# A change to a kernel

A Trainium2 kernel in Tile. Each change is traced through the code before it is run; then its result is given, and at the end why.

## The inputs

From the reference program:

~~~python
D_MODEL = 1024
BATCH = 1
SEQ = 512
DEPTH = 1
DEC_BATCH = 8
DEC_SEQ = 8
PAST_LEN = 4096
PAGE_SIZE = 128
SSM_INNER = D_MODEL
SSM_HEAD_DIM = 64
SSM_HEADS = SSM_INNER // SSM_HEAD_DIM
SSM_GROUPS = 2
SSM_STATE = 128
SSM_CONV = 4
SSM_CHUNK = 64
SSM_CONV_DIM = SSM_INNER + 2 * SSM_GROUPS * SSM_STATE
ML_HEADS = 4
ML_V_DIM = D_MODEL // ML_HEADS
ML_QK_DIM = ML_V_DIM // 2
ML_INNER = ML_HEADS * ML_V_DIM
ML_QK_WIDTH = ML_HEADS * ML_QK_DIM
ML_CHUNK = 64
MIX_WIDTH = SSM_INNER + ML_INNER
IN_WIDTH = SSM_INNER + SSM_CONV_DIM + SSM_HEADS + 2 * ML_QK_WIDTH + ML_INNER + 2 * ML_HEADS + ML_INNER
N_MEM = 256
X_HEADS = 4
X_HEAD_DIM = D_MODEL // X_HEADS
X_WIDTH = X_HEADS * X_HEAD_DIM
FFN_HIDDEN = ((8 * D_MODEL + 3 * 256 - 1) // (3 * 256)) * 256
EPS = 1e-6
kernel_name = 'hymba_ssd_mlstm_memxattn_step'
~~~

The reference program's inputs, by name, type and shape:

~~~text
x_prompt: float32 [1, 512, 1024]
x_sample: float32 [8, 8, 1024]
mem_prompt: float32 [1, 256, 1024]
state_ssm: float32 [1, 8, 16, 64, 128]
state_conv: float32 [1, 8, 3, 1536]
state_mlstm_c: float32 [1, 8, 4, 128, 256]
state_mlstm_n: float32 [1, 8, 4, 128]
state_mlstm_m: float32 [1, 8, 4]
cache_mem_k: float32 [1, 8, 256, 4, 256]
cache_mem_v: float32 [1, 8, 256, 4, 256]
g_pre_mix: float32 [1, 1024]
w_in: float32 [1, 1024, 5656]
conv_w: float32 [1, 4, 1536]
conv_b: float32 [1, 1536]
dt_bias: float32 [1, 16]
a_log: float32 [1, 16]
d_skip: float32 [1, 16]
g_ssm_out: float32 [1, 1024]
b_igate: float32 [1, 4]
b_fgate: float32 [1, 4]
g_mlstm_out: float32 [1, 1024]
w_out: float32 [1, 2048, 1024]
g_post_mix: float32 [1, 1024]
g_mem: float32 [1, 1024]
w_mem_k: float32 [1, 1024, 1024]
w_mem_v: float32 [1, 1024, 1024]
g_pre_x: float32 [1, 1024]
w_xq: float32 [1, 1024, 1024]
w_xo: float32 [1, 1024, 1024]
g_post_x: float32 [1, 1024]
g_pre_ffn: float32 [1, 1024]
w_gate: float32 [1, 1024, 2816]
w_up: float32 [1, 1024, 2816]
w_down: float32 [1, 2816, 1024]
g_post_ffn: float32 [1, 1024]
~~~

## The kernel

This version passes the check below. Parts that the changes do not touch are left out, as marked.

~~~python
from contextlib import ExitStack
import ml_dtypes
import numpy as np
import concourse.bacc as bacc
import concourse.bass as bass
import concourse.tile as tile
from concourse import mybir
from concourse.bass_utils import run_bass_kernel_spmd
F32 = mybir.dt.float32
F32R = mybir.dt.float32r
BF16 = mybir.dt.bfloat16
AF = mybir.ActivationFunctionType
ALU = mybir.AluOpType
AX = mybir.AxisListType
PSUM = bass.MemoryType.PSUM
P = 128
T = 576
TP = 512
TS = 64
NB = 8
KT = 8
EPS = 1e-6
NEG = -1e30
CHUNKS = [(0, 128), (128, 128), (256, 128), (384, 128), (512, 64)]
HALVES = [(0, 256), (256, 320)]
HCHUNKS = [CHUNKS[:2], CHUNKS[2:]]
EHALVES = [(0, 288), (288, 288)]
ECHUNKS = [[(0, 128), (128, 128), (160, 128)], [(288, 128), (416, 128), (448, 128)]]
NFFN = 22
CB = 603
CS = 515
# ... lines 32 to 41 left out
NPAR = _n
# ... lines 43 to 71 left out
def _const16():
    c = np.zeros((P, NC16), np.float32)
    s = {k: c[:, a:b] for k, (a, b) in _c16.items()}
    s["identb"][:] = np.eye(P)
    i = np.arange(P)
    s["maskp"][:] = np.where(i[:, None] <= i[None, :], 0.0, NEG)
    j = np.arange(TS)
    s["masks"][:TS] = np.where((j[:, None] // 8 == j[None, :] // 8) & (j[:, None] <= j[None, :]), 0.0, NEG)
    for k in (0, 32, 64):
        for h in range(16):
            s["sel"][k + h, h] = 1.0
    return c.astype(ml_dtypes.bfloat16)
def _rmask():
    m = np.ones((36, T), np.float32)
    m[:, [0, 128, 256, 384]] = 0.0
    m[:, 512::8] = 0.0
    return m
CUT = 512
CCUT = 128
NWARM = 24
NSS = 5
NWX = 3
TCOPT = dict(schedule_with_timeline_sim=True)
def build(nc, tc, ctx, I, O):
    V, A, G, S, TE = nc.vector, nc.scalar, nc.gpsimd, nc.sync, nc.tensor
    mm = TE.matmul
    cp = ctx.enter_context(tc.tile_pool(name="const", bufs=1))
    wp = ctx.enter_context(tc.tile_pool(name="weights", bufs=1))
    big = ctx.enter_context(tc.tile_pool(name="big", bufs=1))
    pg = ctx.enter_context(tc.tile_pool(name="pg", bufs=3, space=PSUM))
    pa = ctx.enter_context(tc.tile_pool(name="pa", bufs=3, space=PSUM))
    spb = ExitStack()
    pb = spb.enter_context(tc.tile_pool(name="pb", bufs=2, space=PSUM))
    pn = []
    dr = ctx.enter_context(tc.tile_pool(name="dr", bufs=1, space=bass.MemoryType.DRAM))
    def SL(slot, name, dt=F32, shape=(P, KT, T)):
        return big.tile(list(shape), dt, name=name, tag="s%d" % slot, bufs=1)
    def GP(name="g"):
        return pg.tile([P, 512], F32, name=name, tag="g")
    def MP(name="m"):
        return pa.tile([P, 512], F32, name=name, tag="a")
    def BP(name="b"):
        return pb.tile([P, 512], F32, name=name, tag="b")
    def B0(name):
        return pn[0].tile([P, 512], F32, name=name, tag="n0")
    def B1(name):
        return pn[0].tile([P, 512], F32, name=name, tag="n1")
    c32 = cp.tile([P, NC32], F32, name="c32")
    c16 = cp.tile([P, NC16], BF16, name="c16")
    par = cp.tile([P, NPAR], F32, name="par")
    def C32(k):
        a, b = _c32[k]
        return c32[:, a:b]
    def C16(k):
        a, b = _c16[k]
        return c16[:, a:b]
    def PAR(k, j=None, w=1):
        a, b = _cols[k]
        return par[:, a:b] if j is None else par[:, a + j:a + j + w]
    ident, identb, sel, ones = C32("ident"), C16("identb"), C16("sel"), C32("ones")
    loads = []
    def split_w(src, n=1024, cut=CUT, acc=False, pool=None, to=None, raw=None):
        if raw is None:
            raw = wp.tile([P, 1024], F32, name="raw", tag="raw", bufs=2)
        loads.append(S.dma_start(raw[:, :n], src))
        if to:
            split(*to, raw[:, :n])
            return to
        hi, lo = [(pool or wp).tile([P, 1024], F32R, name=k, tag=k, bufs=NWX if pool else 3) for k in ("whi", "wlo")]
        A.copy(hi[:, :n], raw[:, :n])
        for e, a, b in ((V, 0, cut), (G, cut, n)):
            if b > a and e is G and acc:
                A.activation(lo[:, a:b], hi[:, a:b].bitcast(F32), AF.Copy, scale=-1.0)
                G.dma_start(lo[:, a:b], src[:, a:b], accum_op=ALU.add)
            elif b > a:
                e.tensor_tensor(lo[:, a:b], raw[:, a:b], hi[:, a:b].bitcast(F32), op=ALU.subtract)
        return hi, lo
    def split(hi, lo, src, eng=None):
        A.copy(hi, src)
        (eng or V).tensor_tensor(lo, src, hi.bitcast(F32), op=ALU.subtract)
    def gemm(ps, units, xh, xl, t0, n, k0=0, k1=None, order=None):
        tiles = [(hi[:, j * P:(j + 1) * P], lo[:, j * P:(j + 1) * P]) for hi, lo, nk in units for j in range(nk)]
        order = order or range(len(tiles))
        for i, k in list(enumerate(order))[k0:k1]:
            (wh, wl), ah, al = tiles[k], xh(k, t0, n), xl(k, t0, n)
            mm(ps, wh, ah, start=i == 0, stop=False)
            mm(ps, wh, al, start=False, stop=False)
            m = mm(ps, wl, ah, start=False, stop=i == len(tiles) - 1)
        return m
    def gemm2(units, xh, xl, evac, name, halves=(0, 1), alloc=None, order=None, parts=HALVES):
        for i in halves:
            t0, n = parts[i]
            ps = (alloc or GP)(name)[:, :n]
            m = gemm(ps, units, xh, xl, t0, n, order=order)
            evac(t0, n, ps)
        return m
    def act(t):
        return lambda k, t0, n: t[:, k, t0:t0 + n]
    pows, ssq_mm, rops, rows = [], [], [], []
    def rstd_cols(ssq, chunks, name, d=1024.0, alloc=None):
        nch = len(chunks)
        ps = (alloc or BP)("ps_ss")
        for j in range(nch):
            for i, t_ in enumerate(ssq):
                ssq_mm.append(mm(ps[:, j:j + 1], t_[:, chunks[j][0]:chunks[j][0] + P], ones, start=i == 0,
                                 stop=i == len(ssq) - 1, skip_group_check=True))
        return newton(ps[:, :nch], [P, nch], name, d)
    def newton(src, shape, name, d):
        v = cp.tile(shape, F32, name=name + "_v", tag="nt_v", bufs=2)
        y = cp.tile(shape, F32, name=name + "_y", tag="nt_y", bufs=2)
        a = cp.tile(shape, F32, name=name + "_a", tag="nt_a", bufs=2)
        r = cp.tile(shape, F32, name=name + "_r")
        w = shape[1]
        V.tensor_scalar(v, src, 1.0 / d, EPS, op0=ALU.mult, op1=ALU.add)
        pows.append(G.tensor_tensor(y, v, C32("nhalf")[:shape[0], :w], op=ALU.pow))
        V.tensor_tensor(a, y, y, op=ALU.mult)
        V.scalar_tensor_tensor(a, a, -0.5, v, op0=ALU.mult, op1=ALU.mult)
        rops.append(V.scalar_tensor_tensor(r, a, 1.5, y, op0=ALU.add, op1=ALU.mult))
        return r
    def rstd_rows(rc, chunks, out, alloc=None):
        for c0 in range(0, len(chunks), 3):
            part = chunks[c0:c0 + 3]
            b = part[0][0]
            w = part[-1][0] + part[-1][1] - b
            ps = (alloc or BP)("ps_rb")
            for j, (t0, n) in enumerate(part):
                rows.append(TE.transpose(ps[:, t0 - b:t0 - b + n], rc[:n, c0 + j:c0 + j + 1].to_broadcast([n, P]),
                                         ident[:n, :n]))
            A.copy(out[:, b:b + w], ps[:, :w])
        return ps
    def new_ssq(pool, name, w=640):
        s = pool.tile([P, w], F32, name=name, tag="ssq", bufs=2)
        return s
    def add_sq(pool, ssq, src, j, w=T, eng=None, t0=0, q=None):
        if j == 0:
            A.activation(ssq[:, t0:t0 + w], src, AF.Square)
        else:
            if q is None:
                q = pool.tile([P, T if w > 320 else 320], F32, name="sq", tag="sq", bufs=2)
            a = A.activation(q[:, :w], src, AF.Square)
            return a, (eng or V).tensor_tensor(ssq[:, t0:t0 + w], ssq[:, t0:t0 + w], q[:, :w], op=ALU.add)
    def load_mem(hl, raw):
        for k in range(KT):
            A.activation(hl[:, 0, k, :], raw[:, k, :], AF.Copy, scale=PAR("g_mem", k))
            V.scalar_tensor_tensor(hl[:, 1, k, :], raw[:, k, :], PAR("g_mem", k), hl[:, 0, k, :].bitcast(F32),
                                   op0=ALU.mult, op1=ALU.subtract)
    stv = ExitStack()
    ml = stv.enter_context(tc.tile_pool(name="ml", bufs=1, reuse_waits="tile"))
    CT = ml.tile([P, 5, 104], F32, name="CT")
    cumst = ml.tile([80, T], BF16, name="cumst")
    sxst = ml.tile([68, T], BF16, name="sxst")
    mrow = ml.tile([4, TS], F32, name="mrow")
    ncum = ml.tile([P, 4, 16], F32, name="ncum")
    wend = ml.tile([P, 5, 16], F32, name="wend")
    decp = ml.tile([P, 4, 16], F32, name="decp")
    wendm = ml.tile([P, 5, 4], F32, name="wendm")
    scalem = ml.tile([P, 4, 4], F32, name="scalem")
    expnm = ml.tile([P, 4, 4], F32, name="expnm")
# ... lines 230 to 233 left out
    U, UL = act(uh), act(ul)
    rxb = ml.tile([P, T], F32, name="rxb")
    wz = ml.tile([P, 256], BF16, name="wz")
# ... lines 237 to 241 left out
    wi = [[wp.tile([P, 1024], F32R, name=k, tag=k, bufs=3) for k in ("whi", "wlo")] for _ in range(2)]
    raws = [wp.tile([P, 1024], F32, name="raw", tag="raw", bufs=2) for _ in range(2)]
# ... lines 244 to 270 left out
    sp = st.enter_context(tc.tile_pool(name="startp", bufs=1, reuse_waits="tile"))
    ssqx = sp.tile([P, 640], F32, name="ssqx")
# ... lines 273 to 294 left out
    def in_tile(i, evac, cut=CUT):
        if i < 5:
            for (t0, n), ps in zip(HALVES, ps0[i - 1]):
                if ps is None:
                    ps = GP("ps_in")[:, :n]
                    with tc.issue_after(rows[-1].ins):
                        gemm(ps, [(*w3, KT)], U, UL, t0, n)
                evac(t0, n, xs[:, 5 + i, t0:t0 + n] if i < 3 else ps)
        else:
            with tc.issue_after(pows[0].ins), tc.issue_after(rops[0].ins):
                w = split_w(I["win"][i], cut=cut, acc=True)
            gemm2([(*w, KT)], U, UL, evac, "ps_in")
    vts = ml.tile([P, 4, 258], F32, name="vts")
    ghalf = ml.tile([P, KT], F32, name="ghalf")
    V.tensor_scalar(ghalf, PAR("g_ml"), 0.5, None, op0=ALU.mult)
    stb = ExitStack()
    bcp = stb.enter_context(tc.tile_pool(name="bcp", bufs=1, reuse_waits="tile"))
    bc = bcp.tile([P, 4, T], F32, name="bc")
    cdup = bcp.tile([16, 2, TS], F32, name="cdup")
    stgp = ExitStack()
    gp_ = stgp.enter_context(tc.tile_pool(name="gates", bufs=1, reuse_waits="tile"))
    xg = gp_.tile([68, T], F32, name="xg", tag="xg")
    gb = cp.tile([P, 1], F32, name="gb")
    mcol = cp.tile([P, 1], F32, name="mcol")
# ... lines 319 to 337 left out
    cv = st.enter_context(tc.tile_pool(name="conv", bufs=1, reuse_waits="tile"))
    convo = cv.tile([P, 12, 27], F32, name="convo")
    cst = cv.tile([P, 12, NB, 3], F32, name="cst")
    S.dma_start(cst, I["convst"])
    def conv_tile(j, dst):
        cb = cv.tile([P, 604], F32, name="cb", tag="cb", bufs=2)
# ... lines 344 to 346 left out
        def ev(t0, n, ps):
            V.tensor_tensor(cb[:, 3 + t0:259 + t0], ps[:, 0:256], rxb[:, t0:t0 + 256], op=ALU.mult)
            if t0:
                V.tensor_tensor(sm[:, :, 3:11], ps[:, 256:320].rearrange("p (b t) -> p b t", t=8),
                                rxb[:, TP:T].rearrange("p (b t) -> p b t", t=8), op=ALU.mult)
# ... lines 352 to 355 left out
        ac = cv.tile([P, 604], F32, name="ac", tag="ac", bufs=2)
# ... lines 357 to 364 left out
    def qk_tile(j):
        in_tile(13 + j, lambda t0, n, ps: V.scalar_tensor_tensor(
            qk[:, j, t0:t0 + n], ps, float(P ** -0.5) if j < 4 else 1.0, rxb[:, t0:t0 + n], op0=ALU.mult, op1=ALU.mult))
# ... lines 368 to 376 left out
    def row(name, n=68, dt=F32, tag=None):
        return gp_.tile([n, T], dt, name=name, tag=tag or name)
# ... lines 379 to 469 left out
    sd = st.enter_context(tc.tile_pool(name="ssd", bufs=1, reuse_waits="tile"))
    maskp4 = C16("maskp").unsqueeze(1).to_broadcast([P, 4, P])
    states = []
    def ssd_prompt(g):
# ... lines 474 to 477 left out
        btok = sd.tile([P, 4, P], F32, name="btok", tag="btok")
# ... lines 479 to 483 left out
        cbs = sd.tile([P, 512], F32, name="cbs", tag="cbs")
        A.copy(cbs, ps)
        xdt, hs = [], [None]
        for c in range(4):
# ... lines 488 to 490 left out
            xd = sd.tile([P, 8, 64], F32, name="xdt", tag="xdt", bufs=4)
# ... lines 492 to 494 left out
            xe = sd.tile([P, 8, 64], F32, name="xe", tag="xe", bufs=1)
# ... lines 496 to 498 left out
            h = sd.tile([P, 8, 64], F32, name="hs", tag="hs", bufs=4)
# ... lines 500 to 507 left out
        for j in range(4):
# ... lines 509 to 511 left out
            for k in range(2):
# ... lines 513 to 515 left out
                lm = ml.tile([P, 512], F32, name="lm", tag="tmp", bufs=2)
# ... lines 517 to 530 left out
            ec = sd.tile([P, 384], F32, name="ec", tag="ec", bufs=1)
# ... lines 532 to 541 left out
    def stacks(pool, a, b, hb, nb=1):
        r, o = slice(32 * hb, 32 * hb + 32), slice(32 - 32 * hb, 64 - 32 * hb)
        l = slice(64, 96)
        sa_ = pool.tile([96, a.shape[-1]], F32R, name="sta", tag="sta", bufs=nb)
        sb_ = pool.tile([96, b.shape[-1]], F32R, name="stb", tag="stb", bufs=nb)
        A.copy(sa_[r, :], a[r, :])
        A.copy(sa_[o, :], a[r, :])
        V.tensor_tensor(sa_[l, :], a[r, :], sa_[r, :].bitcast(F32), op=ALU.subtract)
        A.copy(sb_[r, :], b[r, :])
        V.tensor_tensor(sb_[o, :], b[r, :], sb_[r, :].bitcast(F32), op=ALU.subtract)
        A.copy(sb_[l, :], b[r, :])
        return sa_, sb_
    st2 = ExitStack()
    sd = st2.enter_context(tc.tile_pool(name="ssds", bufs=1, side="right", reuse_waits="tile"))
    masks8 = C16("masks")[:TS, :].unsqueeze(1).to_broadcast([TS, 8, TS])
    xdts = sd.tile([TS, 16, 64], F32, name="xdts", tag="t4", bufs=3)
    xes = sd.tile([TS, 16, 64], F32, name="xes", tag="t4", bufs=3)
    btk = sd.tile([TS, 2, P], F32, name="btk")
# ... lines 560 to 571 left out
    cpad = sd.tile([P, 2, NB, 32], F32, name="cpad")
# ... lines 573 to 579 left out
    decs = sd.tile([P, 16, NB], F32, name="decs")
    psi = BP("ps_yis")
    for g in range(2):
# ... lines 583 to 588 left out
        lm = sd.tile([TS, 8, TS], F32, name="lms", tag="ts", bufs=1)
        V.tensor_tensor(lm, pb3[:TS], CT[:TS, 4, 8 * g:8 * g + 8].unsqueeze(2).to_broadcast([TS, 8, TS]), op=ALU.subtract)
        G.tensor_tensor(lm, lm, masks8, op=ALU.add)
# ... lines 592 to 599 left out
    yds = sd.tile([P, 8, TS], F32, name="yds", tag="ts", bufs=1)
# ... lines 601 to 604 left out
    ecg = sd.tile([P, 8], F32, name="ecg")
# ... lines 606 to 609 left out
    for b in range(4):
        hns = [sd.tile([P, 16, 64], F32, name="h0", tag="t4", bufs=3) for _ in range(2)]
# ... lines 612 to 619 left out
        for hb in range(2):
            bb, hn, (bst, xst) = 4 * hb + b, hns[hb], hbs[hb]
            bm = sd.tile([96, 256], F32R, name="bm", tag="bm", bufs=1)
# ... lines 623 to 630 left out
    yin = sd.tile([P, 8, 64], F32, name="yin", tag="ts", bufs=1)
# ... lines 632 to 641 left out
    zp = stv.enter_context(tc.tile_pool(name="zp", bufs=1, reuse_waits="tile"))
# ... lines 643 to 649 left out
    def gemm_tok(src, xh_, xl_, chunks, evac, acc=False, units=None):
        units = units or [split_w(src[:, i, :], acc=acc) for i in range(2)]
        for c0 in range(0, len(chunks), 2):
            ps = GP("ps_v")
            for c, (t0, n) in enumerate(chunks[c0:c0 + 2]):
# ... lines 655 to 671 left out
    def v_evac(h):
        def ev(c, ps):
            if c < 4:
                for i in range(2):
                    A.activation(vt4[:, c + i, h, 0:256], ps[:, 256 * i:256 * i + 256], AF.Copy, scale=rx[:, c + i:c + i + 1])
            else:
                A.copy(vts[:TS, h, 0:256], ps[TS:P, 0:256])
                V.tensor_tensor(vts[:TS, h, 0:256], vts[:TS, h, 0:256], ps[:TS, 0:256], op=ALU.add)
                A.activation(vts[:TS, h, 0:256], vts[:TS, h, 0:256], AF.Copy, scale=rx[:TS, 4:5])
        return ev
# ... lines 682 to 684 left out
    mp_ = st.enter_context(tc.tile_pool(name="mlp", bufs=1, reuse_waits="tile"))
    def head_norm(num, ex, n4, pool, name):
        ss = pool.tile([P, n4], F32, name="hn_ss", tag="hn_ss", bufs=2)
        jk = pool.tile([P, 256], F32, name="hn_jk", tag="hn_jk", bufs=1)
        for c in range(n4):
            A.activation(jk, num[:, c, 0:256], AF.Square, accum_out=ss[:, c:c + 1])
        d = pool.tile([P, n4], F32, name="hn_d", tag="hn_d", bufs=2)
# ... lines 692 to 695 left out
        v = pool.tile([P, n4], F32, name="hn_v", tag="hn_v", bufs=2)
        yy = pool.tile([P, n4], F32, name="hn_y", tag="hn_y", bufs=2)
        a = pool.tile([P, n4], F32, name="hn_a", tag="hn_a", bufs=2)
# ... lines 699 to 707 left out
    for h in range(4):
# ... lines 709 to 711 left out
        qs = mp_.tile([P, 384], F32, name="qs", tag="qs", bufs=2)
        A.activation(qs, psb[:, P:TP], AF.Exp)
        G.tensor_tensor(qs, qs, q[:, P:TP], op=ALU.mult)
        dm = mp_.tile([P, 512], F32, name="dm", tag="dm", bufs=2)
# ... lines 716 to 727 left out
        kw = mp_.tile([P, 4, P], F32, name="kw", tag="kw", bufs=2)
        V.tensor_tensor(kw, psk.rearrange("p (c k) -> p c k", c=4), wendm[:, 0:4, h:h + 1].to_broadcast([P, 4, P]),
                        op=ALU.mult)
        num = mp_.tile([P, 4, 257], F32, name="num", tag="num", bufs=2)
        for c in range(4):
# ... lines 733 to 739 left out
            cn = mp_.tile([P, 258], F32, name="cst_", tag="cst_", bufs=4)
# ... lines 741 to 756 left out
    ms = st2.enter_context(tc.tile_pool(name="mls", bufs=1, side="right", reuse_waits="tile"))
# ... lines 758 to 762 left out
    es = ms.tile([P, 4, TS], F32, name="es")
    A.activation(es, pb3, AF.Exp)
    masks4 = C16("masks")[:TS, :].unsqueeze(1).to_broadcast([TS, 4, TS])
    ds_ = ms.tile([TS, 4, TS], F32, name="ds_")
    V.tensor_tensor(ds_, pb3[:TS], CT[:TS, 4, 64:68].unsqueeze(2).to_broadcast([TS, 4, TS]), op=ALU.add)
    G.tensor_tensor(ds_, ds_, masks4, op=ALU.add)
# ... lines 769 to 773 left out
    qpad = ms.tile([P, 4, NB, 32], F32, name="qpad")
# ... lines 775 to 781 left out
    kws = ms.tile([TS, 4, P], F32, name="kws")
    V.tensor_tensor(kws, psk[:TS, :].rearrange("p (h k) -> p h k", h=4),
                    wendm[:TS, 4, :].unsqueeze(2).to_broadcast([TS, 4, P]), op=ALU.mult)
    for hb in range(2):
# ... lines 786 to 791 left out
        for b in range(4):
            bb = 4 * hb + b
            c0 = ms.tile([P, 4, 258], F32, name="c0", tag="t4", bufs=3)
# ... lines 795 to 798 left out
            km = ms.tile([96, 512], F32R, name="km", tag="km", bufs=1)
# ... lines 800 to 807 left out
        num = ms.tile([P, 1, 257], F32, name="nums", tag="nums", bufs=1)
        V.tensor_copy(num[:, 0, :], psn[:, 0:257])
        m4 = ms.tile([4, 4, 32], F32, name="m4t", tag="m4t", bufs=1)
# ... lines 811 to 814 left out
        ex = ms.tile([P, 1], F32, name="exs", tag="exs", bufs=2)
        A.activation(ex, psx[:, 0:1], AF.Exp, scale=-1.0)
        f = head_norm(num, ex, 1, ms, "s")
        hn = ms.tile([P, 256], F32, name="hns", tag="hns", bufs=1)
# ... lines 819 to 825 left out
    def tmp():
        return ml.tile([P, 512], F32, name="tmp", tag="tmp", bufs=2)
    def z_evac(j):
        def ev(t0, n, ps):
            t = tmp()[:, 0:n]
            V.tensor_tensor(ps, ps, rxb[:, t0:t0 + n], op=ALU.mult)
            A.activation(t, ps, AF.Tanh, scale=0.5)
            V.scalar_tensor_tensor(t, t, 1.0, ps, op0=ALU.add, op1=ALU.mult)
            yj = y[:, j, t0:t0 + n]
            V.scalar_tensor_tensor(yj, t, 0.5, yj, op0=ALU.mult, op1=ALU.mult)
            add_sq(None, ssqg[j // 4], yj, j % 4, n, t0=t0, q=t)
        return ev
    ssqg = [zp.tile([P, 640], F32, name="ssqg%d" % g) for g in range(2)]
# ... lines 839 to 842 left out
    big0 = ctx.enter_context(tc.tile_pool(name="big0", bufs=1, side="right", reuse_waits="tile"))
    def SL0(name, dt=F32R):
        return big0.tile([P, KT, T], dt, name=name, tag="s0", bufs=1)
# ... lines 846 to 848 left out
    def gn_stats(g):
        gn_rc[g] = ssqg[g], rstd_cols([ssqg[g]], CHUNKS, "rg%d" % g, 512.0, GP)
    def gn_apply(g):
        rb, rc = gn_rc[g]
        rb = rb[:, 0:T]
        rstd_rows(rc, CHUNKS, rb, GP)
        for j in range(4 * g, 4 * g + 4):
            V.scalar_tensor_tensor(y[:, j, :], y[:, j, :], PAR("g_ssm", j), rb, op0=ALU.mult, op1=ALU.mult)
            split(mixs_h[:, j, :], mixs_l[:, j, :], y[:, j, :])
    mixm_h = SL(3, "mixm_h", F32R)
    mixm_l = SL(4, "mixm_l", F32R)
    ogs = ml.tile([P, KT, TS], F32, name="ogs")
    def og_evac(j):
        def ev(t0, n, ps):
            t = tmp()[:, 0:n]
            V.tensor_tensor(t, ps, rxb[:, t0:t0 + n], op=ALU.mult)
            A.activation(t, t, AF.Tanh, scale=0.5)
            hm = qk[:, 4 * (j % 2) + j // 2, t0:t0 + 256]
            V.scalar_tensor_tensor(hm, t[:, 0:256], 1.0, hm, op0=ALU.add, op1=ALU.mult)
            if t0:
                G.tensor_copy(ogs[:, j, :], t[:, 256:320])
        return ev
    GN = {0: lambda: gn_stats(0), 1: lambda: gn_stats(1), 2: lambda: gn_apply(0), 4: lambda: gn_apply(1)}
    for j in range(8):
        in_tile(29 + j, og_evac(j))
        if j in GN:
            GN[j]()
    for j in range(8):
        hm = qk[:, 4 * (j % 2) + j // 2, 0:TP]
        A.activation(mixm_h[:, j, 0:TP], hm, AF.Copy, scale=ghalf[:, j:j + 1])
        V.scalar_tensor_tensor(mixm_l[:, j, 0:TP], hm, ghalf[:, j:j + 1], mixm_h[:, j, 0:TP].bitcast(F32),
                               op0=ALU.mult, op1=ALU.subtract)
    o4 = ogs.rearrange("p (h d) t -> p h d t", d=2)
    for d in range(2):
        V.scalar_tensor_tensor(o4[:, :, d], o4[:, :, d], 1.0, qk[:, 4 * d:4 * d + 4, TP:T], op0=ALU.add, op1=ALU.mult)
    V.tensor_tensor(ogs, ogs, ghalf.unsqueeze(2).to_broadcast([P, KT, TS]), op=ALU.mult)
    split(mixm_h[:, :, TP:T], mixm_l[:, :, TP:T], ogs)
    stv.close()
    ph = ctx.enter_context(tc.tile_pool(name="rows", bufs=1, reuse_waits="tile"))
    spb.close()
    pn.append(ctx.enter_context(tc.tile_pool(name="pn", bufs=1, space=PSUM, reuse_waits="tile")))
    def ssq_tile(name):
        ssq = ph.tile([P, 640], F32, name=name, tag="ssq", bufs=2)
        G.memset(ssq[:, T:640], 1.0)
        return ssq
    def post_rstd(i, ssq, rb, name):
        return rstd_rows(rstd_cols([ssq], HCHUNKS[i], name, alloc=B0), HCHUNKS[i], rb, B0)
    def post_add(i, f, x, rb, js=range(8), pool=True):
        t0, n = HALVES[i]
        c = slice(t0, t0 + n)
        for j in js:
            e = G if pool and j % 3 == 1 else V
            e.tensor_tensor(f[:, j, c], f[:, j, c], rb[:, c], op=ALU.mult)
            e.tensor_tensor(x[:, j, c], x[:, j, c], f[:, j, c], op=ALU.add)
    def pre_parts(i, x, h_, l_, gain, js=range(8)):
        t0, n = HALVES[i]
        c = slice(t0, t0 + n)
        for j in js:
            A.activation(h_[:, j, c], x[:, j, c], AF.Copy, scale=PAR(gain, j))
            V.scalar_tensor_tensor(l_[:, j, c], x[:, j, c], PAR(gain, j), h_[:, j, c].bitcast(F32),
                                   op0=ALU.mult, op1=ALU.subtract)
    def pre_sums(i, x, ssq, js=range(8)):
        t0, n = HALVES[i]
        for j in js:
            add_sq(ph, ssq, x[:, j, t0:t0 + n], j, n, t0=t0)
    def pre_stats(i, x, ssq, rb, name):
        pre_sums(i, x, ssq)
        rc = rstd_cols([ssq], HCHUNKS[i], name, alloc=B1)
        rstd_rows(rc, HCHUNKS[i], rb, B1)
        return rc
    def rb_tile(name):
        return ph.tile([P, T], F32, name=name, tag="rb", bufs=2)
    recent = {}
    def weights(key, src, n=1024, pool=None, cut=CUT, acc=False):
        for kept in recent.values():
            for k, w in kept:
                if k == key:
                    return w
        kept = recent.setdefault(pool, [])
        kept.append((key, split_w(src, n, cut, acc, pool)))
        if len(kept) > (NWX if pool else 3):
            kept.pop(0)
        return kept[-1][1]
    f = SL(5, "f_mix")
    st = ExitStack()
    at = st.enter_context(tc.tile_pool(name="attn", bufs=1, reuse_waits="tile"))
    PRE = [("g", 0), ("u", 0), ("g", 1), ("u", 1), ("g", 2), ("u", 2)]
    pre = dr.tile([P, len(PRE), 1024], F32, name="pre")
    evs, ahead = [], []
    def presplit(n):
        while ahead:
            n_, t_ = ahead.pop(0)
            h_ = at.tile([P, 1024], F32R, name="preh", tag="prh", bufs=1)
            with tc.issue_after(evs[-1].ins):
                A.copy(h_, t_)
            V.tensor_tensor(t_, t_, h_.bitcast(F32), op=ALU.subtract)
            G.dma_start(pre[:, n_, :], t_)
        for _ in range(n):
            n_ = turns.pop(0)
            k, j = PRE[n_]
            t_ = at.tile([P, 1024], F32, name="prel", tag=("pr", "prl", "mv")[n_ % 3], bufs=1)
            G.dma_start(t_, I["wgate" if k == "g" else "wup"][j])
            ahead.append((n_, t_))
    turns = list(range(len(PRE)))
    memh = at.tile([P, 2, KT, 256], F32R, name="memhl")
    memraw = SL(1, "memraw", F32, (P, KT, 256))
    rmem_b = at.tile([P, 256], F32, name="rmem_b")
    ssqm, ssq = ssq_tile("ssqm"), ssq_tile("ssqo")
    for j in range(8):
        gemm2([(*split_w(I["wout"][j, 0], cut=1024), KT)], act(mixs_h), act(mixs_l),
              lambda t0, n, ps: evs.append(A.copy(f[:, j, t0:t0 + n], ps)), "ps_o1")
        presplit(j < len(PRE))
        if j > 3:
            k2 = slice(2 * j - 8, 2 * j - 6)
            with tc.issue_after(loads[-1].ins):
                S.dma_start(memraw[:, k2, :], I["memT"][:, k2, :])
    def memory(ks):
        for k in ks:
            A.activation(memh[:, 0, k, :], memraw[:, k, :], AF.Copy, scale=PAR("g_mem", k))
            V.scalar_tensor_tensor(memh[:, 1, k, :], memraw[:, k, :], PAR("g_mem", k), memh[:, 0, k, :].bitcast(F32),
                                   op0=ALU.mult, op1=ALU.subtract)
            add_sq(ph, ssqm, memraw[:, k, :], k, 256)
    rmem = {}
    def memory_norm():
        rmem[0] = rstd_cols([ssqm], CHUNKS[:2], "rmem", alloc=B1)
        rstd_rows(rmem[0], CHUNKS[:2], rmem_b, B1)
    def o2_evac(j):
        def ev(t0, n, ps):
            fj = f[:, j, t0:t0 + n]
            V.tensor_tensor(fj, fj, ps, op=ALU.add)
            add_sq(ph, ssq, fj, j, n, t0=t0)
            evs.append(A.activation(fj, fj, AF.Copy, scale=PAR("g_pmix", j)))
        return ev
    def out2(j, i):
        return gemm2([(*weights(("o", j), I["wout"][j, 1], cut=1024), KT)], act(mixm_h), act(mixm_l), o2_evac(j), "ps_o2", [i])
    x = SL(1, "x1")
    S.dma_start(x[:, 0:4, :], I["xT"][:, 0:4, :])
    S.dma_start(x[:, 4:8, :], I["xT"][:, 4:8, :])
    u2h = SL(3, "u2h", F32R)
    u2l = SL(4, "u2l", F32R)
    rb, rb2 = rb_tile("po_rb"), rb_tile("p2_rb")
    ssq2 = ssq_tile("ssq2")
    wmh, wml = SL0("wmh").rearrange("p k t -> p (k t)"), SL(2, "wml", F32R).rearrange("p k t -> p (k t)")
    wm = [(wmh[:, 1024 * i:1024 * i + 1024], wml[:, 1024 * i:1024 * i + 1024]) for i in range(4)]
    def wm_split(i):
        split_w(I["wmk"][6 + i] if i < 2 else I["wmv"][3][:, i - 2, :], to=wm[i])
    def chain2(i, js):
        for j in js:
            post_add(i, f, x, rb, [j], False)
            pre_parts(i, x, u2h, u2l, "g_prex", [j])
    for j in range(4):
        out2(j, 1)
        out2(j, 0)
        memory(range(2 * j, 2 * j + 2))
        wm_split(j)
    memory_norm()
    for j in range(4, 8):
        out2(j, 1)
    m = out2(7, 0)
    with tc.issue_after(m.ins):
        rc = rstd_cols([ssq], HCHUNKS[1], "po1", alloc=B0)
    m = out2(6, 0)
    with tc.issue_after(m.ins):
        rstd_rows(rc, HCHUNKS[1], rb, B0)
    chain2(1, range(0, 4))
    out2(5, 0)
    chain2(1, range(4, 8))
    out2(4, 0)
    rc2 = {}
    s5 = SL(5, "kva", F32, (P, 4608))
    def mem_act(i):
        return lambda k, t0, n: memh[:, i, k, t0:t0 + n]
    def mem_key(h, ws=None):
        mk = at.tile([P, 2, 2, 256], F32R, name="mk", tag="mk", bufs=1)
        mo = at.tile([P, 2, 256], F32, name="mko", tag="mo", bufs=2)
        for kk in range(2):
            ps = GP("ps_mk")[:, 0:256]
            m = gemm(ps, [(*(ws[kk] if ws else split_w(I["wmk"][2 * h + kk])), KT)], mem_act(0), mem_act(1), 0, 256)
            V.tensor_tensor(mo[:, kk, :], ps, rmem_b, op=ALU.mult)
            split(mk[:, 0, kk, :], mk[:, 1, kk, :], mo[:, kk, :], None if ws else G)
        S.dma_start(O["mk"][:, 2 * h:2 * h + 2, :], mo)
        return (mk, m) if ws else mk
    def mem_value(h, ws=None):
        mv = at.tile([P, 2, 2, 256], F32R, name="mv", tag="mv", bufs=1)
        mo = at.tile([P, 2, 256], F32, name="mvo", tag="mo", bufs=2)
        def ev(_, ps):
            for c in range(2):
                A.activation(mo[:, c, :], ps[:, c * 256:(c + 1) * 256], AF.Copy, scale=rmem[0][:, c:c + 1])
            split(mv[:, 0], mv[:, 1], mo)
            S.dma_start(O["mv"][:, :, h * 256:(h + 1) * 256], mo)
        m = gemm_tok(I["wmv"][h], mem_act(0), mem_act(1), CHUNKS[:2], ev, units=ws)
        return (mv, m) if ws else mv
    qh = SL0("qh")
    ql = SL(2, "ql", F32R)
    qsm = at.tile([P, 8, TS], F32, name="qsm")
    def xq(j, i):
        return gemm2([(*weights(("xq", j), I["wxq"][j], cut=1024 if i else CUT), KT)], act(u2h), act(u2l), q_evac(j), "ps_xq", [i])
    def q_evac(j):
        def ev(t0, n, ps):
            c = slice(t0, t0 + 256)
            A.copy(qh[:, j, c], ps[:, 0:256])
            V.tensor_tensor(ql[:, j, c], ps[:, 0:256], qh[:, j, c].bitcast(F32), op=ALU.subtract)
            if t0:
                A.copy(qsm[:, j, :], ps[:, 256:320])
        return ev
    oh, ol = qh, ql
    scol = at.tile([P, 4], F32, name="scol")
    nscol = at.tile([P, 4], F32, name="nscol")
    def score_cols(i):
        V.tensor_scalar(scol[:, 2 * i:2 * i + 2], rc2[i][:, 0:2], 1.0 / 16.0, None, op0=ALU.mult)
        V.tensor_scalar(nscol[:, 2 * i:2 * i + 2], rc2[i][:, 0:2], -1.0 / 16.0, None, op0=ALU.mult)
    def attn_scores(h, mk):
        pr = at.tile([P, 4, 256], F32, name="pr", tag="pr", bufs=1)
        mx = at.tile([P, 4], F32, name="mx", tag="mx", bufs=2)
        sm = at.tile([P, 4], F32, name="sm", tag="sm", bufs=2)
# ... lines 1064 to 1085 left out
    def attn_values(h, pr, mv):
        prh = at.tile([P, 2, 512], F32R, name="prh", tag="prh", bufs=1)
        prl = at.tile([P, 2, 512], F32R, name="prl", tag="prl", bufs=1)
# ... lines 1089 to 1104 left out
    def cached(src):
        t_ = kv[turn[0] % len(kv)].rearrange("p (h m) -> p h m", h=4)
        turn[0] += 1
        S.dma_start(t_, src)
        return t_
    def pick(dst, hb, src, lhs, name):
        for pair in range(2):
            ps = (B0, B1)[pair](name)
            for b2 in range(2):
                b = 2 * pair + b2
                o = ps[:, 256 * b2:256 * b2 + 256]
                for d in range(2):
                    t_ = cached(src[4 * hb + b, :, d])
                    for h in range(4):
                        mm(o[32 * h:32 * h + 32, :], lhs(h, d), t_[:, h, :], start=d == 0, stop=d == 1,
                           skip_group_check=True)
            for b2 in range(2):
# ... lines 1122 to 1127 left out
    def attn_samples_k(hb):
        pr, pt = s5[:, 3072 + 256 * hb:3328 + 256 * hb], s5[:, 3584 + 256 * hb:3840 + 256 * hb]
        pick(pr, hb, I["kc"], lambda h, d: qsm[:, 2 * h + d, 32 * hb:32 * hb + 32], "ps_sa")
        mx = at.tile([P, 1], F32, name="mxs")
        sm = at.tile([P, 1], F32, name="sms")
# ... lines 1133 to 1141 left out
    def attn_samples_v(hb):
        pt, ot = s5[:, 3584 + 256 * hb:3840 + 256 * hb], s5[:, 4096 + 256 * hb:4352 + 256 * hb]
        tt = slice(TP + 32 * hb, TP + 32 * hb + 32)
        pick(ot, hb, I["vc"], lambda h, m: pt[:, m * P + 32 * h:m * P + 32 * h + 32], "ps_os")
        pst = (B0, B1)[hb]("ps_ots")
        for dv in range(2):
            TE.transpose(pst[:, dv * P:(dv + 1) * P], ot[:, dv * P:(dv + 1) * P], ident)
        p4 = pst[:, 0:256].rearrange("p (d h t) -> p h d t", d=2, h=4)
        oh4 = oh[:, :, tt].rearrange("p (h d) t -> p h d t", d=2)
        ol4 = ol[:, :, tt].rearrange("p (h d) t -> p h d t", d=2)
        A.copy(oh4, p4)
        V.tensor_tensor(ol4, p4, oh4.bitcast(F32), op=ALU.subtract)
# ... lines 1154 to 1199 left out
    bx = ctx.enter_context(tc.tile_pool(name="bx", bufs=1, reuse_waits="tile"))
    wxs = ExitStack()
    wx = wxs.enter_context(tc.tile_pool(name="wx", bufs=1, reuse_waits="tile"))
    f = SL(4, "f_xo")
    ssq = ssq_tile("ssqxo")
    def xo(j, i, pool=None):
        t0, n = EHALVES[i]
        ps, w = GP("ps_xo")[:, :n], weights(("xo", j), I["wxo"][j], pool=pool, cut=1024)
        def step(k0, k1):
            m = gemm(ps, [(*w, KT)], act(oh), act(ol), t0, n, k0, k1, [2, 3, 4, 5, 6, 7, 0, 1])
            if k1 < KT:
                return m
            add_sq(ph, ssq, ps, j if i == 0 else XO1.index(j), n, t0=t0)
            return m, A.activation(f[:, j, t0:t0 + n], ps, AF.Copy, scale=PAR("g_postx", j))
        return step
# ... lines 1215 to 1218 left out
    x_d = dr.tile([P, KT, T], F32, name="x_d")
    ct = bx.tile([P, 2, 288], F32, name="ct")
    w3 = bx.tile([P, 4, 1024], F32R, name="w3", tag="b5")
    E = [slice(t0, t0 + n) for t0, n in EHALVES]
    for j in range(8):
        xo(j, 0, wx if 3 < j < 7 else None)(0, KT)
    plan = []
    def at_(p, fn, *a):
        plan.append((p, len(plan), lambda: fn(*a)))
    W, B = {}, {}
    def load(key, src):
        W[key] = wp.tile([P, 1024], F32, name="raw", tag="raw", bufs=2)
        S.dma_start(W[key], src)
    def cast(key, src, low, pool=None):
        hi, lo = [(pool or wp).tile([P, 1024], F32R, name=k, tag=k, bufs=NWX if pool else 3) for k in ("whi", "wlo")]
        A.copy(hi, W[key])
        if low is None:
            A.activation(lo, W[key], AF.Copy, scale=-1.0)
            G.dma_start(lo, src, accum_op=ALU.add)
        else:
            G.dma_start(lo, pre[:, low, :])
        W[key] = hi, lo
    def cast3(u):
        A.copy(w3[:, 2 * u, :], W["gu"[u], 3])
    def low3(u):
        hi, lo = w3[:, 2 * u, :], w3[:, 2 * u + 1, :]
        V.tensor_tensor(lo, W["gu"[u], 3], hi.bitcast(F32), op=ALU.subtract)
        W["gu"[u], 3] = hi, lo
    def product(key, bank, i, k, xh, xl, order=None):
        t0, n = EHALVES[i]
        if k == 0:
            B[key, i] = bank[0]("ps_" + bank[1])[:, :n]
        gemm(B[key, i], [(*W[key], KT)], act(xh), act(xl), t0, n, k, k + 1, order)
    R = {}
    def root_sums(name, ssq, i, alloc):
        ps = alloc("ps_ss")
        for c, (t0, _) in enumerate(ECHUNKS[i]):
            mm(ps[:, c:c + 1], ssq[:, t0:t0 + P], ones, start=True, stop=True, skip_group_check=True)
        v, y, a = [cp.tile([P, 3], F32, name=name + k, tag="nt" + k, bufs=2) for k in ("_v", "_y", "_a")]
        V.tensor_scalar(v, ps[:, :3], 1.0 / 1024.0, EPS, op0=ALU.mult, op1=ALU.add)
        G.tensor_tensor(y, v, C32("nhalf")[:, :3], op=ALU.pow)
        R[name] = v, y, a
    def root_step(name):
        v, y, a = R[name]
        r = cp.tile([P, 3], F32, name=name + "_r")
        V.tensor_tensor(a, y, y, op=ALU.mult)
        V.scalar_tensor_tensor(a, a, -0.5, v, op0=ALU.mult, op1=ALU.mult)
        V.scalar_tensor_tensor(r, a, 1.5, y, op0=ALU.add, op1=ALU.mult)
        R[name] = r
    def root_rows(name, i, alloc):
        ps = alloc("ps_rb")
        for c, (t0, n) in enumerate(ECHUNKS[i]):
            b = t0 - EHALVES[i][0]
            TE.transpose(ps[:, b:b + n], R[name][:, c:c + 1].to_broadcast([P, P]), ident)
        R[name] = ps
    def root_copy(name, i, out):
        A.copy(out[:, E[i]], R[name][:, :288])
    def norm(name, ssq, i, out, alloc, p, d):
        at_(p, root_sums, name, ssq, i, alloc)
        at_(p + 0.4, root_step, name)
        at_(d, root_rows, name, i, alloc)
        at_(d + 0.2, root_copy, name, i, out)
    def resid(i, q):
        o, c = f[:, 2 * q:2 * q + 2, E[i]], x[:, 2 * q:2 * q + 2, E[i]]
        V.tensor_tensor(o, o, rb[:, E[i]].unsqueeze(1).to_broadcast([P, 2, 288]), op=ALU.mult)
        V.tensor_tensor(c, c, o, op=ALU.add)
        A.activation(o, c, AF.Square)
    def fold(i, q):
        if q < 4:
            V.tensor_tensor(f[:, 0:2, E[i]], f[:, 0:2, E[i]], f[:, 2 * q:2 * q + 2, E[i]], op=ALU.add)
        else:
            V.tensor_tensor(ssq3[:, E[i]], f[:, 0, E[i]], f[:, 1, E[i]], op=ALU.add)
    def normed(i, j):
        c = E[i]
        V.scalar_tensor_tensor(f[:, j, c], x[:, j, c], PAR("g_preffn", j), rb3[:, c], op0=ALU.mult, op1=ALU.mult)
        A.copy(u3h[:, j, c], f[:, j, c])
    def low(i, j):
        V.tensor_tensor(u3l[:, j, E[i]], f[:, j, E[i]], u3h[:, j, E[i]].bitcast(F32), op=ALU.subtract)
    def input_norms(i, b):
        for q, p in enumerate((0, 0.45, 0.9, 1.58)):
            at_(b + p, resid, i, q)
        for q, p in ((1, 1.35), (2, 2.03), (3, 2.25), (4, 2.5)):
            at_(b + p, fold, i, q)
    def input_parts(i, b):
        for j in range(KT):
            at_(b + 0.3 * j, normed, i, j)
            at_(b + 0.3 * j + 0.35, low, i, j)
    XO1 = [2, 3, 4, 5, 6, 7, 0, 1]
    def xo_evac(n_, j):
        ps = B[("xo", j), 1]
        q = ph.tile([P, 320], F32, name="sq", tag="sq", bufs=2)[:, :288]
        A.activation(q if n_ else ssq[:, E[1]], ps, AF.Square)
        A.activation(f[:, j, E[1]], ps, AF.Copy, scale=PAR("g_postx", j))
        if n_:
            at_q[n_] = q
    def xo_add(n_):
        V.tensor_tensor(ssq[:, E[1]], ssq[:, E[1]], at_q[n_], op=ALU.add)
    at_q = {}
    for n_, j in enumerate(XO1):
        for k in range(KT):
            at_(n_ + k / 8, product, ("xo", j), (GP, "xo"), 1, k, oh, ol, [2, 3, 4, 5, 6, 7, 0, 1])
        at_(n_ + 1.02, xo_evac, n_, j)
        if n_:
            at_(n_ + 1.3, xo_add, n_)
        if j > 1:
            W["xo", j] = weights(("xo", j), None)
    norm("px0", ssq, 0, rb, B0, 0.49, 1.37)
    input_norms(0, 1.62)
# ... lines 1327 to 1333 left out
    H = []
    def silu(j, i):
        A.activation(ct[:, (j + i) % 2, :], B[("g", j), i], AF.Silu)
    def times(j, i):
        V.tensor_tensor(ct[:, (j + i) % 2, :], ct[:, (j + i) % 2, :], B[("u", j), i], op=ALU.mult)
    def hidden(j, i):
        if not H:
            H.extend((SL0("hh0"), SL(2, "hl0", F32R)))
        split(H[0][:, j, E[i]], H[1][:, j, E[i]], ct[:, (j + i) % 2, :])
    def half_tile(*ms):
        p, n = ms[0][0], len(ms)
        for k in range(KT):
            for m, (_, u, j, i) in enumerate(ms):
                at_(p + (n * k + m) / 8, product, ("gu"[u], j), ((GP, "g"), (MP, "u"))[u], i, k, u3h, u3l)
    def gated(p, j, i, q=0):
        at_(p + 0.03, silu, j, i)
        at_(max(p + 0.23, q), times, j, i)
        at_(max(p + 0.35, q + 0.12), hidden, j, i)
# ... lines 1352 to 1355 left out
    for p, u, j in ((18, 1, 0), (19, 0, 3), (20, 1, 3), (21, 1, 1), (22, 0, 2), (23, 1, 2)):
        half_tile((p, u, j, 1))
        if u:
            gated(p + 1, j, 1)
    order = [(("g", 3), 0.2), (("u", 3), 0.6), (("xo", 0), 2.6), (("xo", 1), 3.6), (("g", 0), 4.6), (("u", 0), 5.6),
             (("g", 1), 6.65), (("u", 1), 7.6), (("g", 2), 8.9), (("u", 2), 10.2)]
    for n_, (key, p) in enumerate(order):
        src = I[{"xo": "wxo", "g": "wgate", "u": "wup"}[key[0]]][key[1]]
        at_(order[n_ - 2][1] + 0.01 if n_ > 1 else -1, load, key, src)
        if key[1] == 3:
            at_(p, cast3, n_)
            at_((0.55, 1.05)[n_], low3, n_)
        else:
            at_(p, cast, key, src, PRE.index(key) if key in PRE else None, wx if key in (("g", 0), ("u", 0), ("g", 1)) else None)
    (B11, B12), (B21, B22) = [[f[:, 4 * k:4 * k + 4, c] for c in E] for k in range(2)]
    def minus(out, a, b):
        V.tensor_tensor(out, a, b, op=ALU.subtract)
    blocks = {}
    def parts(n_):
        k = 5 if n_ < 3 else 1
        if k not in blocks:
            blocks[k] = bx.tile([P, 16, 288], F32R, name="b5", tag="b5") if k == 5 else SL(1, "b1", F32R, (P, 16, 288))
        return [blocks[k][:, 4 * m:4 * m + 4, :] for m in ((2, 3), (0, 1), (0, 1), (2, 3))[n_ - 1]]
    def high(n_, src):
        A.copy(parts(n_)[0], src)
    def lows(n_, src):
        hi, lo = parts(n_)
        V.tensor_tensor(lo, src, hi.bitcast(F32), op=ALU.subtract)
    b11, b21, b22 = [[t_[:, 4 * k:4 * k + 4, c] for t_ in (u3h, u3l)] for k, c in ((0, E[0]), (1, E[0]), (1, E[1]))]
    for p, out, a, b in ((17.1, B11, B12, B11), (17.5, B12, B22, B12), (17.95, B22, B22, B11), (18.4, B21, B21, B22)):
        at_(p, minus, out, a, b)
# ... lines 1387 to 1389 left out
    def gates(j):
        return [[gt[:, 4 * (j // 2 % 2) + 2 * a + i, :] for i in range(2)] for a in range(2)]
    LA, LB = slice(0, 512), slice(512, 1024)
    def K3(t_):
        return t_.rearrange("p (k c) -> p k c", c=P)
    class Pair:
        def __init__(s, j, up, hh, hl):
            s.j, s.up, s.hh, s.hl = j, up, hh, hl
            s.src = I["wup" if up else "wgate"]
            s.r1 = wp.tile([P, 1024], F32, name="raw", tag="raw", bufs=2)
            S.dma_start(s.r1, s.src[j])
        def load(s):
            s.h4, s.ls = [t_[:, 0:4, 288 + P * s.up:416 + P * s.up] for t_ in (u3h, u3l)]
            s.r2 = fp.tile([P, 1024], F32, name="rawx", tag="rawx", bufs=2)
            S.dma_start(s.r2, s.src[s.j + 1])
            s.l1 = fp.tile([P, 1024], F32R, name="wacc", tag="wacc", bufs=2)
            s.low(s.l1, s.r1, s.j)
        def low(s, out, raw, j, c=slice(0, 1024)):
            if ("gu"[s.up], j) in PRE:
                G.dma_start(out, pre[:, PRE.index(("gu"[s.up], j)), c])
            else:
                A.activation(out, raw, AF.Copy, scale=-1.0)
                G.dma_start(out, s.src[j, :, c], accum_op=ALU.add)
        def high1(s):
            s.h1 = wp.tile([P, 1024], F32R, name="whi", tag="whi", bufs=3)
            A.copy(s.h1, s.r1)
        def sums(s):
            V.tensor_tensor(sw[:, LB], s.r2[:, LA], s.r2[:, LB], op=ALU.add)
            V.tensor_tensor(sw[:, LA], sw[:, LB], s.r1[:, LA], op=ALU.subtract)
        def parts2(s):
            s.h2, s.l2 = [wp.tile([P, 1024], F32R, name=k, tag=k, bufs=3) for k in ("whi", "wlo")]
            split(s.h2, s.l2, sw)
        def diffs(s):
            V.tensor_tensor(s.r2[:, LA], s.r1[:, LA], s.r2[:, LA], op=ALU.subtract)
            V.tensor_tensor(s.r1[:, LB], s.r1[:, LB], sw[:, LA], op=ALU.subtract)
        def place3(s):
            s.h3, s.l3 = [wp.tile([P, 1024], F32R, name=k, tag=k, bufs=3) for k in ("whi", "wlo")]
            s.low(s.l3[:, LA], s.r2[:, LB], s.j + 1, LB)
        def parts3(s):
            A.copy(s.h3, s.r2)
            V.tensor_tensor(s.ls, K3(s.r2[:, LA]), K3(s.h3[:, LA]).bitcast(F32), op=ALU.subtract)
        def parts4(s):
            split(s.h4, K3(s.l3[:, LB]), K3(s.r1[:, LB]))
        def factor(s, w):
            if w == 6:
                return s.h4, K3(s.l3[:, LB])
            t_ = [getattr(s, k + "123"[w // 2]) for k in "hl"]
            c = LB if w % 2 else LA
            return K3(t_[0][:, c]), s.ls if w == 4 else K3(t_[1][:, LA if w == 5 else c])
        def prepare(s):
            for step in (s.load, s.place3, s.high1, s.sums, s.parts2, s.diffs, s.parts3, s.parts4):
                step()
        def bank(s):
            return (MP if s.up else GP)("ps_u" if s.up else "ps_g")[:, :288]
        def mul(s, ps, w, b, start=True):
            fh, fl = s.factor(w)
            for k in range(4):
                wh, wl = fh[:, k, :], fl[:, k, :]
                mm(ps, wh, b[0][:, k, :], start=start and k == 0, stop=False, skip_group_check=True)
                mm(ps, wh, b[1][:, k, :], start=False, stop=False, skip_group_check=True)
                m = mm(ps, wl, b[0][:, k, :], start=False, stop=k == 3, skip_group_check=True)
            return m
        def done(s, a, i, ps, more=None):
# ... lines 1453 to 1458 left out
            if more is not None:
                t_ = ct[:, 1, :]
                V.tensor_tensor(t_, ps, more, op=ALU.add)
                ps = t_
            V.tensor_tensor(g, g, ps, op=ALU.mult)
            k = (s.j + a) % 8
            split(s.hh[:, k, E[i]], s.hl[:, k, E[i]], g)
        def early(s):
            s.x, y = s.bank(), s.bank()
            s.mul(s.x, 0, b11)
            c = cc[:, 0:288]
            A.copy(c, s.x)
            s.mul(y, 1, b21)
            s.done(0, 0, y, c)
        def mid(s):
            s.mul(s.x, 2, parts(2), False)
            s.c2, c3 = ct[:, 0, :], cc[:, 288:576]
            s.ev2 = A.copy(s.c2, s.x)
            s.z = s.bank()
            s.mul(s.z, 3, parts(1))
            s.mul(s.x, 4, parts(3), False)
            s.ev3 = A.copy(c3, s.x)
            s.done(1, 1, s.z, c3)
        def late(s):
            s.mul(s.x, 5, parts(4), False)
            s.done(1, 0, s.x)
            s.mul(s.z, 6, b22, False)
            s.done(0, 1, s.z, s.c2)
# ... lines 1487 to 1500 left out
    def down_part(c, nk, j, i, ps, w, k0, k1):
        t0, n = HALVES[i]
        return gemm(ps, [(*w, nk)], act(hh), act(hl), t0, n, k0, k1)
    def down_chunk(c, nk, order, last, w_of, evac):
        ps, n1 = {}, nk - 2
        def get(j, i):
            if (j, i) not in ps:
                ps[j, i] = (GP if len(ps) < 3 or len(ps) % 2 else MP)("ps_dn")[:, :HALVES[i][1]]
            return ps[j, i]
        for n_, (j, i) in enumerate(order[:3]):
# ... lines 1511 to 1517 left out
    def ev_first(n_, j, i, ps, m):
        t0, n = HALVES[i]
        A.copy(f2[:, j, t0:t0 + n], ps)
    def ev_add(n_, j, i, ps, m):
        t0, n = HALVES[i]
        V.tensor_tensor(f2[:, j, t0:t0 + n], f2[:, j, t0:t0 + n], ps, op=ALU.add)
# ... lines 1524 to 1533 left out
    with tc.manual_schedule(engines={TE.engine, A.engine, V.engine, G.engine, S.engine}):
# ... lines 1535 to 1538 left out
        fp = ctx.enter_context(tc.tile_pool(name="ffn", bufs=1, reuse_waits="tile"))
        gt = fp.tile([P, 8, 288], F32, name="gt")
        sw = fp.tile([P, 1024], F32, name="sw")
# ... lines 1542 to 1556 left out
    wdl = bx.tile([P, 16, 288], F32R, name="wdl", tag="b5").rearrange("p a b -> p (a b)").rearrange("p (j c) -> p j c", c=768)
# ... lines 1558 to 1561 left out
    def w_of(j):
        if j not in kept:
            src = I["wdown"][j, :, 2048:2816]
            raw = fp.tile([P, 1024], F32, name="rawx", tag="rawx", bufs=2) if j % 2 else None
            kept[j] = split_w(src, 768, 768, raw=raw, to=None if j > 5 else (wdh[:, j, :], wdl[:, j, :]))
        return kept[j]
    def down_evac(n_, j, i, ps, m):
        t0, n = HALVES[i]
        fj = f2[:, j, t0:t0 + n]
        V.tensor_tensor(fj, fj, ps, op=ALU.add)
        e = add_sq(ph, ssqf, fj, n_, n, t0=t0)
        A.activation(fj, fj, AF.Copy, scale=PAR("g_postffn", j))
        return e
# ... lines 1575 to 1577 left out
    def final0():
        def rows(src, c, d, ps):
            for j in range(4):
                m = TE.transpose(ps[:, j * P:(j + 1) * P], src[:, 4 * d + j, c * P:(c + 1) * P], ident)
            return ps.rearrange("p (j k) -> p j k", j=4), m
        parts = [(c, d) for c in range(2) for d in range(2)]
        xr = [wp.tile([P, 2, 4, P], F32, name="raw", tag="raw", bufs=2) for _ in range(2)]
        xt = [xr[i // 2][:, i % 2] for i in range(4)]
        def put(i):
            A.copy(xt[i], rows(x2, *parts[i], (B1 if i == 3 else GP)("ps_xt"))[0])
# ... lines 1588 to 1619 left out
def _units(w, kt):
    k, m = w.shape
    return np.ascontiguousarray(w.reshape(kt, P, m // P, P).transpose(2, 1, 0, 3).reshape(m // P, P, kt * P))
def _quarters(w):
    return np.ascontiguousarray(w.reshape(2, 4, P, 4, 256).transpose(3, 2, 0, 1, 4).reshape(4, P, 2, 1024))
def _feat(x):
    n = x.shape[0]
    return np.ascontiguousarray(x.T.reshape(KT, P, n).transpose(1, 0, 2))
def pack(inp):
# ... lines 1629 to 1662 left out
    out["wxq"] = _units(i["w_xq"][0], KT)
    out["wxo"] = _units(i["w_xo"][0], KT)
    out["wgate"] = _units(i["w_gate"][0], KT)
    out["wup"] = _units(i["w_up"][0], KT)
    out["wdown"] = _units(i["w_down"][0], NFFN)
    cs = i["state_conv"][0].reshape(NB, 3, 12, P)[:, :, order]
# ... lines 1669 to 1679 left out
OUTS = {"y0": (2, P, KT, P), "y1": (P, KT, 320), "mk": (P, KT, 256), "mv": (P, 2, 1024), "ssmp": (P, 1024), "ssms": (NB, P, 1024),
# ... lines 1681 to 1697 left out
def kernel(**inputs):
    arrays = pack(inputs)
    nc = bacc.Bacc("TRN2", target_bir_lowering=False, num_devices=1)
    I = {k: nc.dram_tensor(k, v.shape, mybir.dt.from_np(v.dtype), kind="ExternalInput").ap() for k, v in arrays.items()}
    O = {k: nc.dram_tensor("o_" + k, s, F32, kind="ExternalOutput").ap() for k, s in OUTS.items()}
    with tile.TileContext(nc, **TCOPT) as tc:
        with ExitStack() as ctx:
            build(nc, tc, ctx, I, O)
    r = run_bass_kernel_spmd(nc, [arrays], core_ids=[0])
    return unpack({k: r.results[0]["o_" + k] for k in OUTS})
~~~

## The check

Each version is built for the chip and then run in the instruction-level simulator with its race detector on. The run must end, and the outputs must be finite and agree with the reference within bounds. A version can fail by a data race, a semaphore race, a deadlock, NaN or inf, wrong values, a read of memory that it has not written, or a refusal by the build. The simulator fills memory that was never written with NaN and refuses most reads of bytes that still belong to an earlier tile. Tile gives a tile its slot at its first write; tiles of one tag take their slots in the order in which the code first writes them, while other ready work may be reordered; a deadlock over slots is found when the kernel is built.

## Change 1, to the kernel above

~~~diff
--- before.py
+++ after.py
@@ -932,7 +932,7 @@
     f = SL(5, "f_mix")
     st = ExitStack()
     at = st.enter_context(tc.tile_pool(name="attn", bufs=1, reuse_waits="tile"))
-    PRE = [("g", 0), ("u", 0), ("g", 1), ("u", 1), ("g", 2), ("u", 2)]
+    PRE = [("xo", 0), ("xo", 1), ("g", 0), ("u", 0), ("g", 1), ("u", 1), ("g", 2), ("u", 2)]
     pre = dr.tile([P, len(PRE), 1024], F32, name="pre")
     evs, ahead = [], []
     def presplit(n):
@@ -947,7 +947,7 @@
             n_ = turns.pop(0)
             k, j = PRE[n_]
             t_ = at.tile([P, 1024], F32, name="prel", tag=("pr", "prl", "mv")[n_ % 3], bufs=1)
-            G.dma_start(t_, I["wgate" if k == "g" else "wup"][j])
+            G.dma_start(t_, I[{"xo": "wxo", "g": "wgate", "u": "wup"}[k]][j])
             ahead.append((n_, t_))
     turns = list(range(len(PRE)))
     memh = at.tile([P, 2, KT, 256], F32R, name="memhl")
~~~

### Trace

1. Inventory of the diff.
   - Hunk 1: `PRE` grows from 6 to 8 entries, with `("xo", 0), ("xo", 1)` in front. This touches the DRAM tile `pre` (now [128, 8, 1024]), `turns`, the argument `j < len(PRE)`, every `PRE.index(...)`, and the tags picked by `n_ % 3`.
   - Hunk 2: the source of the `prel` load becomes a three-way dictionary lookup. No semaphore or PSUM bank is named.

2. Does the new source have the right shape? `pack` prints `out["wxo"] = _units(i["w_xo"][0], KT)`, the same layout as `wgate` and `wup`, so `I["wxo"][j]` is [128, 1024] for j = 0 and 1. The dictionary gives "wxo", "wgate" or "wup" for the three keys. F32 goes to F32 from the gpsimd queue, with no cast. Legal.

3. Space. `pre` is DRAM and grows by 2 * 128 * 1024 * 4 = 1 MiB. In SBUF the tags stay "pr", "prl", "mv", "prh" with `bufs=1`, and the tiles keep 4096 bytes per partition. Nothing grows there.

4. Run the loop `for j in range(8): ... presplit(j < len(PRE))` with the old length 6.
   - j = 0: `ahead` is empty; turn 0 is loaded.
   - j = 1: turn 0 is written by `G.dma_start(pre[:, n_, :], t_)`, turn 1 is loaded.
   - j = 5: turn 4 is written, turn 5 is loaded.
   - j = 6: the argument is False, so `while ahead` writes turn 5 and nothing is loaded. j = 7 does nothing.
   - All six slots are written.

5. The same loop with length 8.
   - j = 0: loads turn 0 (xo 0) under tag "pr". j = 1: writes slot 0, loads turn 1 (xo 1) under "prl".
   - j = 4: writes slot 3, loads turn 4 (g 1) under "prl".
   - j = 7: writes slot 6 (g 2), pops turn 7 (u 2), loads it under tag "prl" (7 % 3 = 1) and appends it to `ahead`.
   - The loop ends there. `j < len(PRE)` was True on all eight trips, so no trip only drained.

6. Does a later line drain `ahead`? The printed code has a single call of `presplit`, the one in this loop. `pre` is written by one line only, inside `while ahead`. The stretch between `attn_samples_v` and the `bx` pool is left out, as are a few shorter ones, so a call there cannot be excluded. In the old program such a call with 0 would have had nothing to do, and with 1 would have popped an empty `turns`. On the printed lines, `pre[:, 7, :]` is never written.

7. Who reads slot 7? `order` contains `(("u", 2), 10.2)`, and `cast` receives `PRE.index(key)` = 7. Since `low` is not None, it runs `G.dma_start(lo, pre[:, low, :])`. `lo` is then the low part of `W["u", 2]`. At position 23, `half_tile((23, 1, 2, 1))` calls `product`, and `gemm` issues `mm(ps, wl, ah, ...)` with it. `times` multiplies that bank into `ct`, and `hidden` splits it into the hidden activations, which feed the down projection and the output. What slot 7 holds would therefore feed PSUM and y.

8. Are the other slots consistent after the shift? Readers look up `PRE.index`, and the writer uses the same position `n_`, so g 0 moves from 0 to 2 on both sides. For xo 0 and xo 1, `cast` now takes the precomputed low part. `A.copy(h_, t_)` rounds to F32R as `A.copy(hi, W[key])` does, and `t_ - h_` is the matching remainder. The accumulating branch with scale -1.0 gave the same quantity. Values are right for slots 0 to 6.

9. Slot waits on the reused tags. Turn 6 takes "pr" after turn 3, whose store was issued at j = 4. Turn 7 takes "prl" after turn 4, stored at j = 5. Later `prl` in `attn_values` waits only for the load into turn 7's tile, which has no other accessor. No cycle appears. Each `h_` under "prh" is read by its subtraction before the next is filled.

10. Ordering through DRAM: `pre` is a Tile tile, so write and read of slots 0 to 6 are tracked. The xo reads, at positions 2.6 and 3.6, come much later than j = 1 and j = 2. This raises nothing.

11. Weighing. One fault stands: the last entry is loaded but never drained, so slot 7 of the DRAM scratch stays unwritten while u 2 reads it. It does not depend on the schedule. The simulator's fill for unwritten memory is NaN, and a plain DMA reads it as the source of `lo`, which the matmul takes. The expected first symptom is NaN on the way to y; a report naming the unwritten read itself is the near alternative. A drain call in an unprinted line is the main way to a pass.

Verdict before the run: it produces NaN or inf (chance of passing: 7 in 100).

### Result

The version produced NaN or inf.

~~~text
NonfiniteError: pre_4907 has 131072 nan elements, 100%
~~~

## Trying a fix

Steps 5 to 7 of the trace found this. The message's 131072 elements are 128 * 1024, one slot of `pre`, all NaN: slot 7, read by the `cast` of ("u", 2). A drain after the loop keeps all eight entries in `PRE`.

~~~diff
--- before.py
+++ after.py
@@ -963,4 +963,5 @@
             with tc.issue_after(loads[-1].ins):
                 S.dma_start(memraw[:, k2, :], I["memT"][:, k2, :])
+    presplit(0)
     def memory(ks):
         for k in ks:
~~~

`presplit(0)` empties `ahead`, so turn 7 gets its copy, subtraction and store to slot 7, and its `range(0)` pops nothing from `turns`. Tile orders the store before the read. No tile shape or count of slots grows; `prh` is taken once more, after its previous subtraction. The next users of `prl` wait for this store. What remains is a fault past position 10.2 that the NaN hid, or a slot order in a left-out line; both look unlikely. Chance of passing: 90 in 100.

The patched version passed the check.

The run confirms that the drain after the loop is enough: slot 7 is written before ("u", 2) reads it, and nothing later fails. The patch cures the fault and gives up no part of the change; the last store now follows the loop. The patched version was not run on a chip.

## Why change 1 failed

The rule comes from the code: a loop that stores each load one call later needs one more call after its last load, or a doubled load earlier. Before the change, six entries left the call at j = 6 to drain only. The NaN fill is the checker's. A chip would be harmed too (not run): whatever the DRAM held in slot 7 would enter the u 2 products as the low part.

The trace in hindsight. The forecast was right, with the true cause. Step 5 decided it by running the loop to j = 7, and step 7 found the reader; both hold. Step 6 could not exclude a drain call in a left-out line; the result settles that nothing wrote the slot before its read. Step 11 left open whether the report would be NaN or an unwritten read; it was NaN, named at `pre` itself and not at a product. The pass of the patched version agrees with steps 8 to 10 on the shifted indices and tag reuse.

To carry over. When entries are added to a list that a loop loads on one trip and stores on the next, run the last trip by hand and check that a drain call still follows the last load.
